# Decoder block with two FFNs, retention, sliding-window and cross attention

A Trainium2 kernel in Tile, and a series of changes to it. Each change is traced through the code, then its result is given.

The kernel turns every projection into a `Unit`, a list of steps over weight pieces that are loaded by `nc.sync` DMAs and split into a high and a low float32r half. Each product is three matmuls into an `acc` tile in PSUM, and the unit's `done` function reads that tile on the scalar and vector engines. Work outside the projections is queued with `later` and run between steps by `run_due`, in the order of a step counter `clock`. Activations live in 8 KiB `blk` tiles and 2 KiB `t2k` tiles of the `work` pool, and `cross` transposes a tile with 32x32 vector transposes and a round trip through DRAM. Tile orders conflicting accesses with semaphores (within a tile, two TensorE instructions get queue order only), and the `order` and `pin` helpers add program-order edges on the engines.

## The inputs

The reference program's inputs, by name, type and shape:

~~~text
x: float32 [1, 256, 2048]
mem: float32 [1, 256, 2048]
ffn1_norm: float32 [1, 2048]
ffn1_w_gate: float32 [1, 2048, 5632]
ffn1_w_up: float32 [1, 2048, 5632]
ffn1_w_down: float32 [1, 5632, 2048]
mix_norm: float32 [1, 2048]
w_in: float32 [1, 2048, 5376]
ret_gn_gain: float32 [1, 1024]
swa_sinks: float32 [1, 16]
w_out: float32 [1, 2048, 2048]
xa_norm: float32 [1, 2048]
mem_norm: float32 [1, 2048]
xa_wq: float32 [1, 2048, 2048]
xa_wkv: float32 [1, 2048, 4096]
xa_wo: float32 [1, 2048, 2048]
ffn2_norm: float32 [1, 2048]
ffn2_w_gate: float32 [1, 2048, 5632]
ffn2_w_up: float32 [1, 2048, 5632]
ffn2_w_down: float32 [1, 5632, 2048]
final_norm: float32 [2048]
~~~

## The kernel

This version passes the check below.

~~~python
import math
from contextlib import ExitStack
import numpy as np
import concourse.bass as bass
import concourse.tile as tile
from concourse import mybir
from concourse.masks import make_identity
from concourse._compat import with_exitstack
F32 = mybir.dt.float32
F32R = mybir.dt.float32r
AF = mybir.ActivationFunctionType
ALU = mybir.AluOpType
AX = mybir.AxisListType
P = 128
S = 256
D = 2048
DFF = 5632
KD = D // P
RH = 8
SH = 16
EPS = 1e-6
NEG = -3.0e38
C_COSR, C_SINR, C_COSS, C_SINS, C_MASK, C_END = 0, 256, 512, 640, 768, 1024
G_FFN1, G_MIX, G_XA, G_MEM, G_FFN2, G_GN = 0, 16, 32, 48, 64, 80
LOOKAHEAD = 3
TAIL = 4
WARM = 9
FIRST = 16
TURN = 6
SWA_EVERY = 5
@with_exitstack
def decoder_block(ctx: ExitStack, tc: tile.TileContext, a: dict, out: bass.AP):
    nc = tc.nc
    const = ctx.enter_context(tc.tile_pool(name="const", bufs=1))
    wpool = ctx.enter_context(tc.tile_pool(name="wpool", bufs=4))
    work = ctx.enter_context(tc.tile_pool(name="work", bufs=1))
    small = ctx.enter_context(tc.tile_pool(name="small", bufs=8))
    dram = ctx.enter_context(tc.tile_pool(name="dram", bufs=4, space=bass.MemoryType.DRAM))
    ps_acc = ctx.enter_context(tc.tile_pool(name="ps_acc", bufs=2, space=bass.MemoryType.PSUM))
    ps_tmp = ctx.enter_context(tc.tile_pool(name="ps_tmp", bufs=4, space=bass.MemoryType.PSUM))
    uid = [0]
    def nm(s):
        uid[0] += 1
        return f"{s}_{uid[0]}"
    def blk(dt=F32R):
        return work.tile([P, 4, 2, S], dt, tag="blk", name=nm("blk"), bufs=13)
    def t2k(dt=F32):
        return work.tile([P, 512], dt, tag="t2k", name=nm("t2k"), bufs=10)
    def tmp_ps(dt=F32):
        return ps_tmp.tile([P, 512], dt, tag="tmp", name=nm("tmp"))
    def sm(n, tag="sm"):
        return small.tile([P, n], F32, tag=tag, name=nm(tag))
    def copy(dst, src, **kw):
        return nc.scalar.activation(dst, src, AF.Copy, **kw)
    def halves(hi, lo, src):
        copy(hi, src)
        nc.vector.tensor_tensor(lo, src, hi, ALU.subtract)
    hT = [const.tile([P, 4, S], F32, tag=f"h{b}", name=f"h{b}") for b in range(4)]
    gains = const.tile([P, 88], F32, tag="gains", name="gains")
    ident = const.tile([P, P], F32, tag="ident", name="ident")
    identr = const.tile([P, P], F32R, tag="identr", name="identr")
    ctab = const.tile([P, C_END], F32, tag="ctab", name="ctab")
    sinks = const.tile([P, SH], F32, tag="sinks", name="sinks")
    mhalf = const.tile([P, 4], F32, tag="mhalf", name="mhalf")
    nc.scalar.dma_start(hT[0][:, :1, :], a["x"][:P, :1, :])
    nc.scalar.dma_start(gains, a["gains"])
    make_identity(nc, ident)
    nc.vector.memset(mhalf, -0.5)
    nc.vector.tensor_copy(identr, ident)
    ones = const.tile([P, P], F32, tag="ones", name="ones")
    nc.vector.memset(ones, 1.0)
    warm = tmp_ps()
    for _ in range(WARM):
        nc.tensor.matmul(warm[:, :P], ident, ident, start=True, stop=True)
    st = {}
    units = []
    tasks = []
    clock = [0]
    def later(delay, fn):
        tasks.append((clock[0] + delay, len(tasks), fn))
    def when(ready, delay, fn):
        def attempt():
            if ready():
                fn()
            else:
                later(1, attempt)
        later(delay, attempt)
    def order(after, ins):
        tc.add_manual_dep(
            ins, after.name,
            mybir.DependencyInfo(mybir.DependencyClass.NoSync, mybir.DependencyReason.DATA),
            reason="program order",
        )
    anchored = (mybir.EngineType.PE, mybir.EngineType.Activation, mybir.EngineType.DVE)
    seen = [0, {}]
    def look():
        known = nc.cur_bb.bb.instructions
        for ins in known[seen[0] :]:
            seen[1][ins.engine] = ins
        seen[0] = len(known)
        return dict(seen[1])
    def run(x):
        tasks.remove(x)
        last = look()
        at = seen[0]
        x[2]()
        for ins in nc.cur_bb.bb.instructions[at:]:
            if ins.engine in anchored and ins.engine in last:
                order(last[ins.engine], ins)
    def run_due():
        while True:
            due = [x for x in tasks if x[0] <= clock[0]]
            if not due:
                return
            run(min(due, key=lambda x: (x[0], x[1])))
    def run_until(ready):
        while not ready():
            run(min(tasks, key=lambda x: (x[0], x[1])))
    class Unit:
        def __init__(self, w, index, n, lhs, done, blocks, per_half=False, pair=False):
            self.w, self.n, self.lhs, self.done = w[2 * index : 2 * index + 2] if pair else w[index], n, lhs, done
            self.blocks, self.per_half, self.pair = list(blocks), per_half, pair
            self.then = None
            units.append(self)
        def steps(self):
            per = 1024 // self.n
            out = [
                (self, b, range(i * per, (i + 1) * per), b if self.pair else b * (4 // per) + i)
                for b in self.blocks
                for i in range(4 // per)
            ]
            return [x + (i == 0, i == len(out) - 1) for i, x in enumerate(out)]
    def together():
        units[-2].then = units[-1]
    def all_steps():
        out = []
        rest = list(units)
        while rest:
            u = rest.pop(0)
            x = u.steps()
            if u.then is None:
                out += x
            else:
                y = rest.pop(0).steps()
                nx, ny = (sum(z[1] == s[-1][1] for z in s) for s in (x, y))
                out += x[:-nx] + y[:-ny] + x[-nx:] + y[-ny:]
        return out
    def load(w, piece, count):
        wf = wpool.tile([P, 2, 1024], F32, tag="wf", name=nm("wf"), bufs=3)
        nc.sync.dma_start(wf[:, :count, :], w[piece : piece + count].rearrange("c p n -> p c n"))
        return [wf[:, i, :] for i in range(count)]
    def load_pair(w, piece):
        wf = wpool.tile([P, 2, 1024], F32, tag="wf", name=nm("wf"), bufs=3)
        nc.sync.dma_start(wf, w[:, piece].rearrange("f p n -> p f n"))
        v = wf.rearrange("p f (k n) -> p k f n", n=S)
        return [v[:, 2 * i : 2 * i + 2] for i in range(2)]
    def split(wf, n, parts, after=None):
        wh, wl = (wpool.tile([P, 1024], F32R, tag=x, name=nm(x)) for x in ("wh", "wl"))
        if len(wf.shape) == 4:
            dst = [x.rearrange("p (k f n) -> p k f n", k=2, f=2) for x in (wh, wl)]
            for i in range(parts):
                ks = slice(i * 2 // parts, (i + 1) * 2 // parts)
                halves(dst[0][:, ks], dst[1][:, ks], wf[:, ks])
                if after is not None:
                    after(i)
        else:
            for i in range(parts):
                cs = slice(i * 1024 // parts, (i + 1) * 1024 // parts)
                halves(wh[:, cs], wl[:, cs], wf[:, cs])
        return [x.rearrange("p (k n) -> p k n", n=n) for x in (wh, wl)]
    def pin(engines=None):
        prev = {}
        for ins in nc.cur_bb.bb.instructions:
            if engines is not None and ins.engine not in engines:
                continue
            if ins.engine in prev:
                order(prev[ins.engine], ins)
            prev[ins.engine] = ins
    def run_stream():
        steps = all_steps()
        steps[:FIRST] = [x for y in zip(steps[: FIRST // 2], steps[FIRST // 2 : FIRST]) for x in y]
        loaded = []
        for i in range(0, FIRST, 4):
            if i == 0:
                both, dst = [], []
                for u, _, _, piece, _, _ in steps[:2]:
                    wf = wpool.tile([P, 2, 1024], F32, tag="wf", name=nm("wf"), bufs=3)
                    v = wf.rearrange("p f (k n) -> p k f n", n=S)
                    dst.append(wf)
                    both.append([v[:, 2 * j : 2 * j + 2] for j in range(2)])
                src = [x[0].w[:, x[3]].rearrange("f p n -> p f n") for x in steps[:2]]
                for j, lo, hi in ((0, 0, S), (0, S, 2 * S), (1, 0, 2 * S), (0, 2 * S, 1024), (1, 2 * S, 1024)):
                    if j == 0 and lo > 0:
                        load_x(0, lo // S, hi // S)
                    nc.sync.dma_start(dst[j][:, :, lo:hi], src[j][:, :, lo:hi])
            else:
                load_x(i // 4, 0, 4)
                both = [load_pair(steps[i + j][0].w, steps[i + j][3]) for j in range(2)]
            loaded.extend(both[j][h] for h in range(2) for j in range(2))
        ready = {}
        nxt = [0]
        def prepare(upto):
            while nxt[0] < min(upto, len(steps)):
                at = nxt[0]
                if at == len(loaded):
                    u, piece = steps[at][0], steps[at][3]
                    if u.pair:
                        loaded.extend(load_pair(u.w, piece))
                        continue
                    two = at + 1 < len(steps) and steps[at + 1][0] is u and steps[at + 1][3] == piece + 1
                    loaded.extend(load(u.w, piece, 1 + two))
                if at == 0:
                    ready[at] = split(loaded[at], steps[at][0].n, 2, lambda k: n1.some(0, [hT[0][:, k : k + 1, :]], k))
                else:
                    ready[at] = split(loaded[at], steps[at][0].n, 2 if at < 4 else 1)
                nxt[0] += 1
        def by_tokens(u, acc, x, wh, wl, ks, t, first, last):
            ts = slice(t * P, (t + 1) * P)
            o = acc[:, t, : u.n]
            for i, k in enumerate(ks):
                three(
                    o, x[:, k, 0, ts], x[:, k, 1, ts], wh[:, i, :], wl[:, i, :],
                    first and i == 0, last and i == len(ks) - 1,
                )
        held = []
        for at, (u, b, ks, _, first, last) in enumerate(steps):
            if at < FIRST:
                prepare(at + 2 if at == 0 else at + 1)
                run_due()
                prepare(at + 2 if at < 8 else at + 1 + LOOKAHEAD)
            else:
                run_due()
                if at == FIRST:
                    pin()
                prepare(at + 1 + LOOKAHEAD)
            run_until(lambda: b in u.lhs)
            x = u.lhs[b]
            if first:
                u.acc = [ps_acc.tile([P, 2, 512], F32, tag="acc", name=nm("acc"))] * 2
                if u.per_half:
                    u.acc[1] = ps_acc.tile([P, 2, 512], F32, tag="acc", name=nm("acc"))
            wh, wl = ready.pop(at)
            if at == 0:
                for i, k in enumerate(ks):
                    for t in range(2):
                        by_tokens(u, u.acc[t], x, wh[:, i : i + 1, :], wl[:, i : i + 1, :], [k], t, first and i == 0, False)
            else:
                for t in range(2):
                    y = (u, u.acc[t], x, wh, wl, ks, t, first, last)
                    if u.per_half and t == 1 and at >= len(steps) - TAIL:
                        held.append(y)
                    else:
                        by_tokens(*y)
            clock[0] += 1
            if last:
                if u.per_half:
                    u.done(u.acc[0], 0)
                    for y in held:
                        by_tokens(*y)
                    u.done(u.acc[1], 1)
                else:
                    u.done(u.acc[0])
        run_until(lambda: not tasks)
        pin([mybir.EngineType.SP])
    def turn(src):
        tp = [tmp_ps() for _ in range(2)]
        for kk in range(4):
            for t in range(2):
                nc.tensor.transpose(
                    tp[kk // 2][:, (kk % 2) * S + t * P : (kk % 2) * S + (t + 1) * P], src(t, kk), ident
                )
        return tp
    def split_turned(tp, gcol):
        x = blk()
        for b in range(2):
            v = tp[b].rearrange("p (k s) -> p k s", k=2)
            if gcol is None:
                ks = slice(2 * b, 2 * b + 2)
                halves(x[:, ks, 0, :], x[:, ks, 1, :], v)
            else:
                gained(x[:, 2 * b : 2 * b + 2], v, gcol + 2 * b)
        return x
    def gained(x, v, gcol):
        for k in range(v.shape[1]):
            g = gains[:, gcol + k : gcol + k + 1]
            copy(x[:, k, 0, :], v[:, k, :], scale=g)
            nc.vector.scalar_tensor_tensor(x[:, k, 1, :], v[:, k, :], g, x[:, k, 0, :], ALU.mult, ALU.subtract)
    class Norm:
        def __init__(self, gcol, name, spread=True):
            self.gcol, self.spreads = gcol, spread
            self.blocks = {}
            self.rs = const.tile([P, 2], F32, tag=name, name=name)
            self.sums = self.rows = None
            self.left = 4
            self.ready = False
        def block(self, b, src):
            self.some(b, src, 0)
        def some(self, b, src, k):
            if b not in self.blocks:
                self.blocks[b] = blk()
            x = self.blocks[b]
            for v in src:
                gained(x[:, k : k + v.shape[1]], v, self.gcol + 4 * b + k)
                k += v.shape[1]
        def stat(self, src):
            for v in src:
                for k in range(0, v.shape[1], 2):
                    y = t2k()
                    nc.scalar.activation(y.rearrange("p (k s) -> p k s", k=2), v[:, k : k + 2, :], AF.Square)
                    if self.sums is None:
                        self.sums = y
                    else:
                        nc.vector.tensor_tensor(self.sums, self.sums, y, ALU.add)
            self.left -= 1
            if self.left == 0:
                later(2, self.finish)
        def finish(self):
            tp = tmp_ps()
            for t in range(2):
                for i in range(2):
                    at = i * S + t * P
                    nc.tensor.matmul(
                        tp[:, t : t + 1], self.sums[:, at : at + P], ones[:, :1], start=i == 0, stop=i == 1
                    )
            ms = sm(2, "ms")
            nc.vector.tensor_scalar(ms, tp[:, :2], 1.0 / D, EPS, ALU.mult, ALU.add)
            nc.gpsimd.tensor_tensor(self.rs, ms, mhalf[:, :2], ALU.pow)
            self.ready = True
            if self.spreads:
                later(3, self.spread)
        def spread(self):
            tp = tmp_ps()
            for t in range(2):
                rep = t2k()[:, :P]
                nc.vector.tensor_scalar(rep, ones, self.rs[:, t : t + 1], None, ALU.mult)
                nc.tensor.transpose(tp[:, t * P : (t + 1) * P], rep, ident)
            self.rows = work.tile([P, S], F32, tag="rows", name=nm("rows"), bufs=2)
            copy(self.rows, tp[:, :S])
        def scale(self, t):
            return self.rs[:, t : t + 1]
        def spread_over(self, x):
            run_until(lambda: self.rows is not None)
            r = self.rows.rearrange("p (o s) -> p o s", o=1).broadcast_to([P, 2, S])
            nc.vector.tensor_tensor(x, x, r, ALU.mult)
    def squares_of(x):
        return x if len(x.shape) == 4 else x.rearrange("p (q g j) -> p q g j", q=4, g=4)
    def cross(src, then, room=None, delay=TURN):
        out, boxes = [], []
        for i, v in enumerate(src):
            sq = t2k()
            nc.vector.transpose(sq.rearrange("p (g q j) -> p q g j", g=4, q=4), squares_of(v))
            box = dram.tile([P, 512], F32, tag="box", name=nm("box"))
            nc.gpsimd.dma_start(box, sq)
            boxes.append(box.rearrange("(i r) (g n) -> g r i n", i=4, g=4))
        for i, box in enumerate(boxes):
            dst = t2k() if room is None else room[i]
            for g in range(4):
                nc.gpsimd.dma_start(dst[32 * g : 32 * g + 32, :].rearrange("p (i n) -> p i n", i=4), box[g])
            out.append(dst.rearrange("p (i q j) -> p q i j", i=4, q=4))
        later(delay, lambda: then(out))
    def halves_of(out, x):
        for t in range(2):
            hi, lo = (x[:, :, c, t * P : (t + 1) * P].rearrange("p q (a j) -> p q a j", a=4) for c in range(2))
            halves(hi, lo, out[t])
        return x
    def three(o, ah, al, bh, bl, start, stop):
        nc.tensor.matmul(o, ah, bh, start=start, stop=False)
        nc.tensor.matmul(o, ah, bl, start=False, stop=False)
        nc.tensor.matmul(o, al, bh, start=False, stop=stop)
    def to_h(w, lhs, factor, blocks, norm=None, then=None):
        def done(acc, b):
            def add(out):
                for t in range(2):
                    v = hT[b][:, :, t * P : (t + 1) * P].rearrange("p q (a j) -> p q a j", a=4)
                    nc.vector.tensor_tensor(v, v, out[t], ALU.add)
                if norm is not None:
                    norm.block(b, [hT[b]])
                    norm.stat([hT[b]])
                if then is not None:
                    then(b)
            if factor == 1.0:
                cross([acc[:, t, :] for t in range(2)], add)
            else:
                s = [t2k() for _ in range(2)]
                for t in range(2):
                    copy(s[t], acc[:, t, :], scale=factor)
                cross(s, add, s)
        for b in range(4):
            Unit(w, b, 512, lhs, lambda acc, b=b: done(acc, b), blocks, pair=True)
    def ffn(norm, w_gate, w_up, down):
        gated = {}
        made = {}
        acts = {}
        def gate_done(b):
            def done(acc):
                assert norm.ready
                gated[b] = [t2k() for _ in range(2)]
                for t in range(2):
                    nc.scalar.activation(gated[b][t], acc[:, t, :], AF.Silu, scale=norm.scale(t))
            return done
        def up_done(b):
            def done(acc):
                s = gated.pop(b)
                for t in range(2):
                    nc.vector.scalar_tensor_tensor(s[t], acc[:, t, :], norm.scale(t), s[t], ALU.mult, ALU.mult)
                def made(out):
                    acts[b] = halves_of(out, blk())
                cross(s, made, s)
            return done
        for g, fbs in enumerate((range(0, 6), range(6, 11))):
            for b in fbs:
                Unit(w_gate, b, 512, norm.blocks, gate_done(b), range(4), pair=True)
                Unit(w_up, b, 512, norm.blocks, up_done(b), range(4), pair=True)
                if b == 0 and norm is not n1:
                    together()
            down(g, acts, fbs)
    n1 = Norm(G_FFN1, "n1", spread=False)
    for b in range(4):
        if b == 0:
            later(0, lambda: n1.some(0, [hT[0][:, 2:, :]], 2))
        else:
            later(4 * b - 1, lambda b=b: n1.block(b, [hT[b]]))
        later(4 * b + (b < 3), lambda b=b: n1.stat([hT[b]]))
    def load_x(b, lo, hi):
        nc.sync.dma_start(hT[b][:, lo:hi, :], a["x"][b * P : (b + 1) * P, lo:hi, :])
    def load_tables():
        nc.sync.dma_start(ctab, a["ctab"])
        nc.sync.dma_start(sinks, a["sinks"])
    later(24, load_tables)
    nmix = Norm(G_MIX, "nmix")
    def near_mix(b):
        if b == 0:
            st["dmat"] = blk(F32).rearrange("p k c s -> p (k c) s")
            nc.sync.dma_start(st["dmat"], a["dmat"].rearrange("p (n s) -> p n s", n=RH))
    def ffn1_down(g, acts, fbs):
        if g == 0:
            to_h(a["ffn1_w_down"], acts, 0.5, fbs)
        else:
            to_h(a["ffn1_w_down"], acts, 0.5, fbs, nmix, near_mix)
    ffn(n1, a["ffn1_w_gate"], a["ffn1_w_up"], ffn1_down)
    mixT = {}
    def rope(x, t, nh, dst):
        c, s1, s2 = (
            ctab[:, at + t * 64 : at + t * 64 + w].rearrange("p (o d) -> p o d", o=1).broadcast_to([P, nh, w])
            for at, w in ((C_COSS, 64), (C_SINS, 32), (C_SINS + 32, 32))
        )
        r = t2k()[:, : nh * 64].rearrange("p (n d) -> p n d", n=nh)
        nc.vector.tensor_tensor(r[:, :, :32], x[:, :, 32:], s1, ALU.mult)
        nc.vector.tensor_tensor(r[:, :, 32:], x[:, :, :32], s2, ALU.mult)
        nc.vector.tensor_tensor(x, x, c, ALU.mult)
        nc.vector.tensor_tensor(dst, x, r, ALU.add)
    def scaled(acc, t, n, norm):
        x = t2k()
        copy(x[:, :n], acc[:, t, :n], scale=norm.scale(t))
        return x
    def skv_done(acc):
        box = blk().rearrange("p k c s -> p (k c s)")
        st["k"] = box[:, :1024].rearrange("p (g c s) -> p g c s", g=2, c=2)
        st["v"] = box[:, 1024:1536].rearrange("p (t c d) -> p t c d", t=2, c=2)
        kd = []
        for t in range(2):
            x = scaled(acc, t, 256, nmix)
            halves(st["v"][:, t, 0, :], st["v"][:, t, 1, :], x[:, P:S])
            r = t2k()[:, :S].rearrange("p (g c d) -> p g c d", g=2, c=2)
            rope(x[:, :P].rearrange("p (g d) -> p g d", g=2), t, 2, r[:, :, 0, :])
            nc.vector.tensor_copy(r[:, :, 1, :], r[:, :, 0, :])
            kd.append(r)
        def turned():
            tp = tmp_ps()
            for g in range(2):
                for t in range(2):
                    nc.tensor.transpose(
                        tp[:, g * S + t * P : g * S + (t + 1) * P], kd[t][:, g, :, :].rearrange("p c d -> p (c d)"),
                        ident,
                    )
            halves(st["k"][:, :, 0, :], st["k"][:, :, 1, :], tp.rearrange("p (g s) -> p g s", g=2))
        later(4, turned)
    def swa_group(g, t, heads, q, probs):
        nh = len(heads)
        nkey = (t + 1) * P
        per = S // nkey
        s = t2k()
        sv3 = s.rearrange("p (n k) -> p n k", n=nh)
        mask = ctab[:, C_MASK + S - nkey : C_MASK + S].rearrange("p (o k) -> p o k", o=1).broadcast_to([P, per, nkey])
        for b in range(2):
            ps = tmp_ps().rearrange("p (n c k) -> p n c k", n=per, c=2)
            for n in range(per):
                nc.tensor.matmul(
                    ps[:, n, :, :], q[:, heads[b * per + n], t * P : (t + 1) * P], st["k"][:, g, :, :nkey],
                    start=True, stop=True,
                )
            sb = sv3[:, b * per : (b + 1) * per, :]
            nc.vector.scalar_tensor_tensor(sb, ps[:, :, 0, :], 64 ** -0.5, mask, ALU.mult, ALU.add)
            nc.vector.scalar_tensor_tensor(sb, ps[:, :, 1, :], 64 ** -0.5, sb, ALU.mult, ALU.add)
        h0 = g * 8 + heads[0]
        sk = sinks[:, h0 : h0 + nh]
        m, nmx, den, es = (sm(4, x)[:, :nh] for x in ("m", "nmx", "den", "es"))
        nc.vector.tensor_reduce(m, sv3, AX.X, ALU.max)
        nc.vector.tensor_tensor(m, m, sk, ALU.max)
        nc.vector.tensor_scalar(nmx, m, -1.0, None, ALU.mult)
        nc.vector.tensor_tensor(es, sk, m, ALU.subtract)
        for n in range(nh):
            nc.scalar.activation(sv3[:, n, :], sv3[:, n, :], AF.Exp, bias=nmx[:, n : n + 1], accum_out=den[:, n : n + 1])
        nc.scalar.activation(es, es, AF.Exp)
        nc.vector.tensor_tensor(den, den, es, ALU.add)
        nc.vector.reciprocal(den, den)
        nc.vector.tensor_tensor(
            sv3, sv3, den.rearrange("p (n o) -> p n o", o=1).broadcast_to([P, nh, nkey]), ALU.mult
        )
        def second():
            tp = tmp_ps()
            for n in range(4):
                nc.tensor.transpose(tp[:, n * P : (n + 1) * P], s[:, n * P : (n + 1) * P], ident)
            tv = tp.rearrange("p (n b s) -> p n b s", n=nh, b=t + 1)
            if not probs:
                if t == 0:
                    probs.append([t2k(F32R).rearrange("p (n s) -> p n s", n=4) for _ in range(2)])
                else:
                    x = blk().rearrange("p k c s -> p k (c s)").rearrange("p k (n s) -> p k n s", n=4)
                    probs.extend([x[:, 2 * kb, :, :], x[:, 2 * kb + 1, :, :]] for kb in range(2))
            ns = slice(heads[0] % 4, heads[0] % 4 + nh)
            for kb in range(t + 1):
                hi, lo = probs[kb]
                halves(hi[:, ns, :], lo[:, ns, :], tv[:, :, kb, :])
            if ns.stop == 4:
                later(3, lambda: swa_values(g, t, heads[-1] // 4, probs))
        later(5, second)
    def swa_values(g, t, u, probs):
        o = tmp_ps()
        for odd in range(2):
            od = o[:64, odd * S : (odd + 1) * S]
            for kb in range(t + 1):
                ph, pl = (x[:, odd::2, :] for x in probs[kb])
                vh, vl = (st["v"][:, kb, c, g * 64 : (g + 1) * 64] for c in range(2))
                three(od, vh, vl, ph, pl, kb == 0, kb == t)
        x = st["swa"][g][:, 2 * u : 2 * u + 2, :, t * P : (t + 1) * P]
        for odd in range(2):
            rows = slice(odd * 64, odd * 64 + 64)
            halves(x[rows, :, 0, :], x[rows, :, 1, :], o[:64, odd * S : (odd + 1) * S].rearrange("p (k s) -> p k s", k=2))
        st["swa_left"] -= 1
        if st["swa_left"] == 0:
            mixT[2], mixT[3] = st["swa"]
    def sq_done(g):
        def done(acc):
            if g == 0:
                st["swa"] = [blk() for _ in range(2)]
                st["swa_left"] = 8
            z = blk().rearrange("p k c s -> p (k c s)").rearrange("p (t n c d) -> p t n c d", t=2, n=8, c=2)
            q = blk().rearrange("p k c s -> p (k c) s")
            for t in range(2):
                x = scaled(acc, t, 512, nmix)
                r = t2k().rearrange("p (n d) -> p n d", n=8)
                rope(x.rearrange("p (n d) -> p n d", n=8), t, 8, r)
                halves(z[:, t, :, 0, :], z[:, t, :, 1, :], r)
            def turned(b):
                for n in (4 * b, 4 * b + 2):
                    tp = tmp_ps(F32R)
                    for i in range(2):
                        for t in range(2):
                            nc.tensor.transpose(
                                tp[:, i * S + t * P : i * S + (t + 1) * P],
                                z[:, t, n + i, :, :].rearrange("p c d -> p (c d)"), identr,
                            )
                    copy(q[:, n : n + 2, :], tp.rearrange("p (n s) -> p n s", n=2))
                probs = []
                for t, heads, p in (
                    (0, range(4 * b, 4 * b + 4), []),
                    (1, range(4 * b, 4 * b + 2), probs),
                    (1, range(4 * b + 2, 4 * b + 4), probs),
                ):
                    st["swa_at"] = max(st.get("swa_at", 0) + SWA_EVERY, clock[0] + 1)
                    later(st["swa_at"] - clock[0], lambda t=t, heads=tuple(heads), p=p: swa_group(g, t, heads, q, p))
            later(5, lambda: turned(0))
            later(6, lambda: turned(1))
        return done
    def rqk_done(g, which):
        def done(acc):
            def finish(out):
                if "rot" not in st:
                    st["rot"] = ctab[:, C_COSR : C_COSR + 512].rearrange("p (c s) -> p c s", c=2)
                    nmix.spread_over(st["rot"])
                if which == 0:
                    st["qk"] = blk(F32)
                qk = st["qk"]
                for t in range(2):
                    x = out[t]
                    cos, sin = (
                        st["rot"][:, c, t * P : (t + 1) * P].rearrange("p (o a j) -> p o a j", o=1, a=4)
                        .broadcast_to([P, 4, 4, 32]) for c in range(2)
                    )
                    r = squares_of(t2k())
                    nc.vector.tensor_tensor(r[:64], x[64:], sin[64:], ALU.mult)
                    nc.vector.tensor_tensor(r[64:], x[:64], sin[:64], ALU.mult)
                    nc.vector.tensor_tensor(x, x, cos, ALU.mult)
                    dst = qk[:, :, which, t * P : (t + 1) * P].rearrange("p q (a j) -> p q a j", a=4)
                    nc.vector.tensor_tensor(dst, x, r, ALU.add)
                if which == 1:
                    for i in range(4):
                        later(1 + i // 2, lambda i=i: ret_scores(g, i, qk))
            cross([acc[:, t, :] for t in range(2)], finish)
        return done
    def ret_scores(g, i, qk):
        ps = tmp_ps()
        nc.tensor.matmul(ps[:, :S], qk[:, i, 1, :P], qk[:, i, 0, :], start=True, stop=True)
        nc.tensor.matmul(ps[:, S : S + P], qk[:, i, 1, P:], qk[:, i, 0, P:], start=True, stop=True)
        sT = t2k()
        dm = st["dmat"][:, g * 4 + i, :]
        nc.vector.tensor_tensor(sT[:, :S], ps[:, :S], dm, ALU.mult)
        nc.vector.tensor_tensor(sT[:, S : S + P], ps[:, S : S + P], dm[:, :P], ALU.mult)
        st["sT", g, i] = sT
    def rv_done(g):
        def done(acc):
            v = [scaled(acc, t, 512, nmix) for t in range(2)]
            st["ret"] = v
            def half(t):
                o = tmp_ps()
                for i in range(4):
                    sT = st["sT", g, i]
                    cols = slice(i * P, (i + 1) * P)
                    if t == 0:
                        nc.tensor.matmul(o[:, cols], sT[:, :P], v[0][:, cols], start=True, stop=True)
                    else:
                        nc.tensor.matmul(o[:, cols], sT[:, P:S], v[0][:, cols], start=True, stop=False)
                        nc.tensor.matmul(o[:, cols], sT[:, S : S + P], v[1][:, cols], start=False, stop=True)
                mv = sm(8, "mv")
                rs = sm(4, "gnr")
                ve = sm(4, "gnv")
                for i in range(4):
                    bs = sm(6, "bs")
                    nc.vector.bn_stats(bs, o[:, i * P : (i + 1) * P])
                    nc.vector.bn_aggr(mv[:, 2 * i : 2 * i + 2], bs)
                mv3 = mv.rearrange("p (n c) -> p n c", c=2)
                nc.vector.tensor_scalar(ve, mv3[:, :, 1], EPS, None, ALU.add)
                nc.gpsimd.tensor_tensor(rs, ve, mhalf, ALU.pow)
                for i in range(4):
                    cols = slice(i * P, (i + 1) * P)
                    nc.vector.tensor_scalar(
                        v[t][:, cols], o[:, cols], mv[:, 2 * i : 2 * i + 1], rs[:, i : i + 1],
                        ALU.subtract, ALU.mult,
                    )
            later(4, lambda: half(1))
            later(5, lambda: half(0))
        return done
    def rg_done(g):
        def done(acc):
            ret = st["ret"]
            for t in range(2):
                sg = t2k()
                nc.scalar.activation(sg, acc[:, t, :], AF.Silu, scale=nmix.scale(t))
                nc.vector.tensor_tensor(ret[t], ret[t], sg, ALU.mult)
            def turned():
                tp = turn(lambda t, kk: ret[t][:, kk * P : (kk + 1) * P])
                mixT[g] = split_turned(tp, G_GN + 4 * g)
            later(3, turned)
        return done
    Unit(a["w_in_skv"], 0, 256, nmix.blocks, skv_done, range(4))
    for g in range(2):
        Unit(a["w_in_sq"], g, 512, nmix.blocks, sq_done(g), range(4))
        if g == 0:
            together()
    for g in range(2):
        for which in range(2):
            Unit(a["w_in_rqk"], which * 2 + g, 512, nmix.blocks, rqk_done(g, which), range(4), pair=True)
        Unit(a["w_in_rvg"], g, 512, nmix.blocks, rv_done(g), range(4))
        Unit(a["w_in_rvg"], 2 + g, 512, nmix.blocks, rg_done(g), range(4))
    nxa = Norm(G_XA, "nxa")
    nmem = Norm(G_MEM, "nmem")
    keys, vals, xo = {}, {}, {}
    def mem_block(b):
        m = [t2k().rearrange("p (k s) -> p k s", k=2) for _ in range(2)]
        for i in range(2):
            nc.sync.dma_start(m[i], a["mem"][b * P : (b + 1) * P, 2 * i : 2 * i + 2, :])
        def made():
            nmem.block(b, m)
            nmem.stat(m)
        later(3, made)
    def out_done(b):
        nxa.stat([hT[b]])
        if b == 0:
            for b in range(4):
                later(1 + 4 * b, lambda b=b: mem_block(b))
    to_h(a["w_out"], mixT, 1.0, (2, 3, 0, 1), None, out_done)
    def put_done(norm, dst, i, then=None):
        def done(acc):
            s = [scaled(acc, t, 512, norm) for t in range(2)]
            def made(out):
                dst[i] = halves_of(out, blk())
                if then is not None:
                    then()
            cross(s, made, s, TURN - 1)
        return done
    def v_done(i):
        def done(acc):
            v = blk().rearrange("p k c s -> p (k c s)").rearrange("p (c t n) -> p c t n", c=2, t=2)
            for t in range(2):
                copy(v[:, 0, t, :], acc[:, t, :], scale=nmem.scale(t))
                nc.vector.scalar_tensor_tensor(
                    v[:, 1, t, :], acc[:, t, :], nmem.scale(t), v[:, 0, t, :], ALU.mult, ALU.subtract
                )
            vals[i] = v
            if i == 2:
                for b in range(4):
                    later(2 + 2 * b, lambda b=b: nxa.block(b, [hT[b]]))
        return done
    for i in range(4):
        Unit(a["xa_wk"], i, 512, nmem.blocks, put_done(nmem, keys, i), range(4), pair=True)
    for i in range(4):
        Unit(a["xa_wv"], i, 512, nmem.blocks, v_done(i), range(4))
    xscale = 512 ** -0.5
    queries = {}
    def attend(i):
        q, k, v = queries[i], keys[i], vals[i]
        ps = tmp_ps()
        for t in range(2):
            ts = slice(t * P, (t + 1) * P)
            for d in range(4):
                three(
                    ps[:, t * S : (t + 1) * S], q[:, d, 0, ts], q[:, d, 1, ts], k[:, d, 0, :], k[:, d, 1, :],
                    d == 0, d == 3,
                )
        m, den = sm(2, "xm"), sm(2, "xden")
        p = t2k()
        nc.vector.tensor_reduce(m, ps.rearrange("p (t k) -> p t k", t=2), AX.X, ALU.max)
        nc.vector.tensor_scalar(m, m, -xscale, None, ALU.mult)
        for t in range(2):
            nc.scalar.activation(
                p[:, t * S : (t + 1) * S], ps[:, t * S : (t + 1) * S], AF.Exp,
                bias=m[:, t : t + 1], scale=xscale, accum_out=den[:, t : t + 1],
            )
        nc.vector.reciprocal(den, den)
        for t in range(2):
            ts = slice(t * S, (t + 1) * S)
            nc.vector.tensor_scalar(p[:, ts], p[:, ts], den[:, t : t + 1], None, ALU.mult)
        def probs():
            tq = tmp_ps()
            for mt in range(2):
                for t in range(2):
                    nc.tensor.transpose(
                        tq[:, mt * S + t * P : mt * S + (t + 1) * P], p[:, t * S + mt * P : t * S + (mt + 1) * P], ident
                    )
            ph, pl = (t2k(F32R) for _ in range(2))
            halves(ph, pl, tq)
            def values():
                o = [tmp_ps() for _ in range(2)]
                for d in range(4):
                    ds = slice(d * P, (d + 1) * P)
                    for mt in range(2):
                        ms = slice(mt * S, (mt + 1) * S)
                        three(
                            o[d // 2][:, (d % 2) * S : (d % 2) * S + S], v[:, 0, mt, ds], v[:, 1, mt, ds],
                            ph[:, ms], pl[:, ms], mt == 0, mt == 1,
                        )
                xo[i] = split_turned(o, None)
            later(1, values)
        later(2, probs)
    for i in range(4):
        Unit(a["xa_wq"], i, 512, nxa.blocks, put_done(nxa, queries, i, lambda i=i: attend(i)), range(4), pair=True)
    n2 = Norm(G_FFN2, "n2", spread=False)
    to_h(a["xa_wo"], xo, 1.0, range(4), n2, lambda b: begin_ffn2(b))
    units[-3].then, units[-4].then = None, units[-3]
    h = []
    parts = const.tile([P, 2, 5], F32, tag="parts", name="parts")
    frs = const.tile([P, 2], F32, tag="frs", name="frs")
    fgain = {}
    def turn_h(b):
        if b == 0:
            h.extend(blk(F32).rearrange("p k c s -> p (k c s)") for _ in range(2))
        def made(out):
            for t in range(2):
                copy(squares_of(h[t][:, b * 512 : (b + 1) * 512]), out[t])
        cross([hT[b][:, :, t * P : (t + 1) * P].rearrange("p q (a j) -> p q a j", a=4) for t in range(2)], made)
    def squares(part, src):
        junk = t2k()
        nc.scalar.activation(junk[:, : src.shape[-1]], src, AF.Square, accum_out=part)
    def ffn2_down(g, acts, fbs):
        for nb in range(4):
            if g == 0:
                Unit(a["ffn2_w_down"], nb, 512, acts, lambda acc, nb=nb: first_down(nb, acc), fbs)
            elif nb < 3:
                Unit(a["ffn2_w_down"], nb, 512, acts, lambda acc, nb=nb: last_down(nb, acc), fbs)
            else:
                Unit(a["ffn2_w_down"], nb, 512, acts, very_last, fbs, per_half=True)
    def add_down(acc, t, at, width, a0=0):
        hs = h[t][:, at : at + width]
        nc.vector.scalar_tensor_tensor(hs, acc[:, t, a0 : a0 + width], 0.5, hs, ALU.mult, ALU.add)
        return hs
    def first_down(nb, acc):
        for t in range(2):
            add_down(acc, t, nb * 512, 512)
    def last_down(nb, acc):
        for b in (2, 3) if nb == 2 else (nb,):
            fgain[b] = t2k()
            nc.sync.dma_start(fgain[b], a["final_norm"][:, b * 512 : (b + 1) * 512].broadcast_to([P, 512]))
        for t in range(2):
            hs = add_down(acc, t, nb * 512, 512)
            squares(parts[:, t, nb : nb + 1], hs)
            nc.vector.tensor_tensor(hs, hs, fgain[nb], ALU.mult)
    def very_last(acc, t):
        for c in range(2):
            hs = add_down(acc, t, 1536 + c * S, S, c * S)
            squares(parts[:, t, 3 + c : 4 + c], hs)
        rs = frs[:, t : t + 1]
        ms = sm(1, "ms")
        nc.vector.tensor_reduce(ms, parts[:, t, :], AX.X, ALU.add)
        nc.vector.tensor_scalar(ms, ms, 1.0 / D, EPS, ALU.mult, ALU.add)
        nc.gpsimd.tensor_tensor(rs, ms, mhalf[:, :1], ALU.pow)
        for b in (1, 0, 3, 2):
            o = t2k()
            hs = h[t][:, b * 512 : (b + 1) * 512]
            if b == 3:
                nc.vector.scalar_tensor_tensor(o, hs, rs, fgain[3], ALU.mult, ALU.mult)
            elif b == 1:
                nc.vector.tensor_scalar(o, hs, rs, None, ALU.mult)
            else:
                copy(o, hs, scale=rs)
            nc.sync.dma_start(out[t * P : (t + 1) * P, b * 512 : (b + 1) * 512], o)
    def begin_ffn2(b):
        if b == 3:
            for b in range(4):
                later(6 + 4 * b, lambda b=b: turn_h(b))
    ffn(n2, a["ffn2_w_gate"], a["ffn2_w_up"], ffn2_down)
    run_stream()
def _tables():
    f = np.float32
    pos = np.arange(S, dtype=f)
    cols = np.zeros((P, C_END), f)
    for d, cc, cs in ((128, C_COSR, C_SINR), (64, C_COSS, C_SINS)):
        inv = f(10000.0) ** (-np.arange(0, d, 2, dtype=f) / f(d))
        ang = pos[:, None] * inv[None, :]
        cos, sin = np.cos(ang), np.sin(ang)
        cos = np.concatenate([cos, cos], axis=1)
        if d == 128:
            cols[:, cc : cc + S] = cos.T
            cols[:, cs : cs + S] = np.concatenate([sin, -sin], axis=1).T
        else:
            sin = np.concatenate([-sin, sin], axis=1)
            cols[:, cc : cc + P] = np.concatenate([cos[:P], cos[P:]], axis=1)
            cols[:, cs : cs + P] = np.concatenate([sin[:P], sin[P:]], axis=1)
    q = np.arange(P)[:, None]
    k = np.arange(P)[None, :]
    cols[:, C_MASK : C_MASK + P] = np.where(k > q, 0.0, NEG)
    cols[:, C_MASK + P : C_MASK + S] = np.where(k <= q, 0.0, NEG)
    j = np.arange(P)[:, None].astype(np.float64)
    c = np.arange(S)[None, :].astype(np.float64)
    dmat = np.zeros((P, RH * S), f)
    for n in range(RH):
        lg = np.log1p(-np.exp2(-5.0 - n))
        dmat[:, n * S : (n + 1) * S] = np.where(c >= j, np.exp(np.maximum(c - j, 0.0) * lg), 0.0) * 128.0 ** -0.5
    return cols, dmat
def _pieces(w, n):
    k = 1024 // n
    return w.reshape(w.shape[0] // (k * P), k, P, w.shape[1] // n, n).transpose(3, 0, 2, 1, 4).reshape(
        w.shape[1] // n, -1, P, 1024
    )
def _turned(x):
    return x.T.reshape(4, 4, P, S).transpose(0, 2, 1, 3).reshape(4 * P, 4, S)
def kernel(**inputs):
    import concourse.bacc as _bacc
    from concourse.bass_utils import run_bass_kernel_spmd as _run
    x = {k: np.asarray(v) for k, v in inputs.items()}
    arrays = {
        "x": _turned(x["x"][0]),
        "mem": _turned(x["mem"][0]),
        "gains": np.concatenate(
            [x[n].reshape(-1, P) for n in ("ffn1_norm", "mix_norm", "xa_norm", "mem_norm", "ffn2_norm", "ret_gn_gain")]
        ).T,
        "sinks": np.broadcast_to(x["swa_sinks"].reshape(1, SH), (P, SH)),
        "final_norm": x["final_norm"].reshape(1, D),
    }
    arrays["ctab"], arrays["dmat"] = _tables()
    w = {n: x[n][0] for n in x if x[n].ndim == 3}
    for n in ("ffn1_w_gate", "ffn1_w_up", "ffn1_w_down", "w_out", "xa_wq", "xa_wo", "ffn2_w_gate", "ffn2_w_up"):
        arrays[n] = _pieces(w[n], 256)
    arrays["ffn2_w_down"] = _pieces(w["ffn2_w_down"], 512)
    arrays["w_in_rqk"] = _pieces(w["w_in"][:, :2048], 256)
    arrays["w_in_rvg"] = _pieces(w["w_in"][:, 2048:4096], 512)
    arrays["w_in_sq"] = _pieces(w["w_in"][:, 4096:5120], 512)
    arrays["w_in_skv"] = _pieces(w["w_in"][:, 5120:], 256)
    arrays["xa_wk"] = _pieces(w["xa_wkv"][:, :D], 256)
    arrays["xa_wv"] = _pieces(w["xa_wkv"][:, D:], 512)
    arrays = {f"in_{k}": np.ascontiguousarray(v) for k, v in arrays.items()}
    nc = _bacc.Bacc("TRN2", target_bir_lowering=False, num_devices=1)
    aps = {
        k[3:]: nc.dram_tensor(k, v.shape, mybir.dt.from_np(v.dtype), kind="ExternalInput").ap()
        for k, v in arrays.items()
    }
    out = nc.dram_tensor("out", (S, D), F32, kind="ExternalOutput").ap()
    with tile.TileContext(nc) as tc:
        decoder_block(tc, aps, out)
    r = _run(nc, [arrays], core_ids=[0])
    return r.results[0]["out"].reshape(1, S, D)
~~~

## The check

Each version is built for the chip and then run in the instruction-level simulator with its race detector on. The run must end, and the outputs must be finite and agree with the reference within bounds. A version can fail by a data race (a PSUM bank conflict among them), a semaphore race, a deadlock, NaN or inf, wrong values, a read of memory that it has not written, or a refusal by the build. The simulator fills memory that was never written with NaN and refuses most reads of bytes that still belong to an earlier tile. Tile gives a tile its slot at its first write; tiles of one tag take their slots in the order in which the code first writes them, while other ready work may be reordered; a deadlock over slots is found when the kernel is built.

## Change 1, to the kernel above

~~~diff
--- before.py
+++ after.py
@@ -648,10 +648,18 @@
                 sg = t2k()
                 nc.scalar.activation(sg, acc[:, t, :], AF.Silu, scale=nmix.scale(t))
                 nc.vector.tensor_tensor(ret[t], ret[t], sg, ALU.mult)
-            def turned():
-                tp = turn(lambda t, kk: ret[t][:, kk * P : (kk + 1) * P])
-                mixT[g] = split_turned(tp, G_GN + 4 * g)
-            later(3, turned)
+            def turned(out):
+                x = blk()
+                for t in range(2):
+                    for k in range(4):
+                        hi, lo = (
+                            x[:, k, c, t * P : (t + 1) * P].rearrange("p (a j) -> p a j", a=4) for c in range(2)
+                        )
+                        g1 = gains[:, G_GN + 4 * g + k : G_GN + 4 * g + k + 1]
+                        copy(hi, out[t][:, k], scale=g1)
+                        nc.vector.scalar_tensor_tensor(lo, out[t][:, k], g1, hi, ALU.mult, ALU.subtract)
+                mixT[g] = x
+            cross(ret, turned)
         return done
     Unit(a["w_in_skv"], 0, 256, nmix.blocks, skv_done, range(4))
     for g in range(2):
@@ -663,23 +671,33 @@
             Unit(a["w_in_rqk"], which * 2 + g, 512, nmix.blocks, rqk_done(g, which), range(4), pair=True)
         Unit(a["w_in_rvg"], g, 512, nmix.blocks, rv_done(g), range(4))
         Unit(a["w_in_rvg"], 2 + g, 512, nmix.blocks, rg_done(g), range(4))
-    nxa = Norm(G_XA, "nxa")
-    nmem = Norm(G_MEM, "nmem")
+    nxa = Norm(G_XA, "nxa", 4)
+    nmem = Norm(G_MEM, "nmem", 4)
     keys, vals, xo = {}, {}, {}
     def mem_block(b):
-        m = [t2k().rearrange("p (k s) -> p k s", k=2) for _ in range(2)]
-        for i in range(2):
-            nc.sync.dma_start(m[i], a["mem"][b * P : (b + 1) * P, 2 * i : 2 * i + 2, :])
+        if b % 2 == 0:
+            st["mem"] = blk(F32).rearrange("p k c s -> p (k c) s")
+        m = st["mem"][:, 4 * (b % 2) : 4 * (b % 2) + 4, :]
+        nc.sync.dma_start(m, a["mem"][b * P : (b + 1) * P])
         def made():
-            nmem.block(b, m)
-            nmem.stat(m)
+            nmem.block(b, [m])
+            nmem.stat([m])
         later(3, made)
     def out_done(b):
         nxa.stat([hT[b]])
         if b == 0:
             for b in range(4):
                 later(1 + 4 * b, lambda b=b: mem_block(b))
-    to_h(a["w_out"], mixT, 1.0, (2, 3, 0, 1), None, out_done)
+    to_h(a["w_out"], mixT, 1.0, (0, 2, 3, 1), None, out_done)
+    units[-4].then = units[-3]
+    def k_done(i):
+        put = put_done(nmem, keys, i)
+        def done(acc):
+            put(acc)
+            if i == 0:
+                for b in range(4):
+                    later(2 + 3 * b, lambda b=b: nxa.block(b, [hT[b]]))
+        return done
     def put_done(norm, dst, i, then=None):
         def done(acc):
             s = [scaled(acc, t, 512, norm) for t in range(2)]
~~~

The change sends `ret` through `cross` instead of PE transposes, loads `mem` into `blk` tiles, passes 4 as `spread` for two norms, and reorders and interleaves the `w_out` units. Two things are to be checked: whether the `t2k` tiles of `cross(ret, turned)` get slots without a circular wait, and whether thirteen `blk` slots cover `st["mem"]` beside the live `mixT` and `nmem.blocks` tiles.

`rg_done` runs at clocks 316 and 348. At 316 the live `t2k` tiles are the two of `ret` and one `s` from the `swa_group` at clock 312; the `st["sT", g, i]` tiles had their last readers in `half` at 312 and 313. Two `sg`, two `sq` and two `dst` tiles bring the sum to nine of ten slots even if none is freed meanwhile, and at 348 the same sum is eight. Until `turned` reads `dst` at 322, `second` and `swa_group` at 317 add two `probs` tiles and one `s`, which makes six live at most. The crosses of the two interleaved units, at 362 and 364, need eight together. No first write has to wait for a tile whose last access stands later in the code, so no circle forms.

From clock 348 on, `nmix.blocks`, `st["dmat"]` and the box of `skv_done` have no readers left. `out_done(0)` runs at 368, so `st["mem"]` tiles are first written at 369 and 377, and `nmem.block` makes tiles at 372, 376, 380 and 384. The last step on `mixT` is 379. Even with its four tiles still held at 384, one `mem` and four `nmem.blocks` tiles bring the sum to nine of thirteen slots. `nmem.finish` follows at 386, before the first `put_done` reads `nmem.scale` at 388.

`turned` assigns `mixT[1]` at 354, and the interleaved units first use it at step 360. The 4 only counts as true in `if self.spreads:`.

Verdict: it passes the check.

Result: the version passed the check.

## Change 2, to the kernel above

~~~diff
--- before.py
+++ after.py
@@ -414,13 +414,13 @@
                 if b == 0 and norm is not n1:
                     together()
             down(g, acts, fbs)
-    n1 = Norm(G_FFN1, "n1", spread=False)
+    n1 = Norm(G_FFN1, "n1", 2)
     for b in range(4):
         if b == 0:
             later(0, lambda: n1.some(0, [hT[0][:, 2:, :]], 2))
         else:
             later(4 * b - 1, lambda b=b: n1.block(b, [hT[b]]))
-        later(4 * b + (b < 3), lambda b=b: n1.stat([hT[b]]))
+        later(4 * b + 2 * (b < 3), lambda b=b: n1.stat([hT[b]]))
     def load_x(b, lo, hi):
         nc.sync.dma_start(hT[b][:, lo:hi, :], a["x"][b * P : (b + 1) * P, lo:hi, :])
     def load_tables():
~~~

The change passes 2 instead of `False` as the `spread` argument of `n1` and runs the `n1.stat` calls of the first three blocks one step later. Two things are to be checked: whether `n1.finish` runs after all four `stat` calls and before the assertion in `gate_done`, and whether the added `n1.rows` tile gives its `rows` slot back for the later norms.

The four `stat` calls are now due at clocks 2, 6, 10 and 12, since `2 * (b < 3)` is zero for the last block. The call at 12 brings `self.left` to 0, and `later(2, self.finish)` makes `finish` due at 14. The first 16 steps alternate the gate and up units, so the gate unit ends with step 14. `run_due` at the start of that step runs `finish`, which sets `self.ready`, and `gate_done` asserts it afterwards, at clock 15.

The `rows` tag has two slots. The 2 counts as true in `if self.spreads:`, so `spread` runs at 17 and `copy(self.rows, tp[:, :S])` writes `n1.rows`. `spread_over` is called on `nmix` alone, so that copy is the only access of `n1.rows` and its slot is free after it. Only `nmix.rows` is held for a later reader, which leaves one slot for the others in turn.

The two `rep` tiles of `spread` join two `s` and two `sq` tiles of the first `cross`: six of ten `t2k` slots.

Verdict: it passes the check.

Result: the version passed the check.

## Change 3, to the kernel above

~~~diff
--- before.py
+++ after.py
@@ -45,7 +45,7 @@
     def blk(dt=F32R):
         return work.tile([P, 4, 2, S], dt, tag="blk", name=nm("blk"), bufs=13)
     def t2k(dt=F32):
-        return work.tile([P, 512], dt, tag="t2k", name=nm("t2k"), bufs=10)
+        return work.tile([P, 512], dt, tag="t2k", name=nm("t2k"), bufs=14)
     def tmp_ps(dt=F32):
         return ps_tmp.tile([P, 512], dt, tag="tmp", name=nm("tmp"))
     def sm(n, tag="sm"):
~~~

The change raises the number of slots of the `t2k` tag in the `work` pool from 10 to 14. Two things are to be checked: whether the four added 2 KiB slots fit in each SBUF partition beside the `const`, `wpool`, `work` and `small` tiles, and whether every `t2k` slot is reused only after the last access of its earlier tile.

A `blk` tile holds 4 * 2 * 256 fp32 values per partition, 8 KiB, and its 13 slots take 104 KiB. A `t2k` tile holds 512 values, 2 KiB, and 14 slots take 28 KiB. The two `rows` slots add 2 KiB. All of this is the `work` pool.

`const` and `wpool` are opened before it. In `const`, the four `hT` tiles take 16 KiB, `ctab` 4 KiB, `ident`, `identr` and `ones` 1.5 KiB together, and `gains` 352 bytes. In `wpool`, three `wf` slots take 24 KiB, and four slots each of `wh` and `wl` take 32 KiB. The sum with `work` is about 211.8 KiB. The Trainium skill, page "SBUF — State Buffer", gives about 208 KiB usable per partition on trn2 once the DMA-descriptor scratch is set aside. `work` does not fit behind the other two, even before `small` is counted.

Slot reuse is not what breaks: Tile's release of a slot depends on every access of the earlier tile, whatever the slot count. The build cannot place the `work` pool.

Verdict: the build refuses it.

Result: the version was refused by the build.

~~~text
ValueError: Not enough space for pool "work" with 134 kb per partition, max_allocated=0 in MemoryType.SB. There was 129.65625 kb per partition left
  Pool allocated at kernel.py:36
  line 889, in kernel: decoder_block(tc, aps, out)
~~~

## Change 4, on top of change 1

~~~diff
--- before.py
+++ after.py
@@ -45,7 +45,7 @@
     def blk(dt=F32R):
         return work.tile([P, 4, 2, S], dt, tag="blk", name=nm("blk"), bufs=13)
     def t2k(dt=F32):
-        return work.tile([P, 512], dt, tag="t2k", name=nm("t2k"), bufs=10)
+        return work.tile([P, 512], dt, tag="t2k", name=nm("t2k"), bufs=14)
     def tmp_ps(dt=F32):
         return ps_tmp.tile([P, 512], dt, tag="tmp", name=nm("tmp"))
     def sm(n, tag="sm"):
@@ -523,7 +523,7 @@
                 hi, lo = probs[kb]
                 halves(hi[:, ns, :], lo[:, ns, :], tv[:, :, kb, :])
             if ns.stop == 4:
-                later(3, lambda: swa_values(g, t, heads[-1] // 4, probs))
+                later(4, lambda: swa_values(g, t, heads[-1] // 4, probs))
         later(5, second)
     def swa_values(g, t, u, probs):
         o = tmp_ps()
@@ -596,7 +596,7 @@
                     nc.vector.tensor_tensor(dst, x, r, ALU.add)
                 if which == 1:
                     for i in range(4):
-                        later(1 + i // 2, lambda i=i: ret_scores(g, i, qk))
+                        later(4 + i // 2, lambda i=i: ret_scores(g, i, qk))
             cross([acc[:, t, :] for t in range(2)], finish)
         return done
     def ret_scores(g, i, qk):
@@ -648,18 +648,10 @@
                 sg = t2k()
                 nc.scalar.activation(sg, acc[:, t, :], AF.Silu, scale=nmix.scale(t))
                 nc.vector.tensor_tensor(ret[t], ret[t], sg, ALU.mult)
-            def turned(out):
-                x = blk()
-                for t in range(2):
-                    for k in range(4):
-                        hi, lo = (
-                            x[:, k, c, t * P : (t + 1) * P].rearrange("p (a j) -> p a j", a=4) for c in range(2)
-                        )
-                        g1 = gains[:, G_GN + 4 * g + k : G_GN + 4 * g + k + 1]
-                        copy(hi, out[t][:, k], scale=g1)
-                        nc.vector.scalar_tensor_tensor(lo, out[t][:, k], g1, hi, ALU.mult, ALU.subtract)
-                mixT[g] = x
-            cross(ret, turned)
+            def turned():
+                tp = turn(lambda t, kk: ret[t][:, kk * P : (kk + 1) * P])
+                mixT[g] = split_turned(tp, G_GN + 4 * g)
+            later(3, turned)
         return done
     Unit(a["w_in_skv"], 0, 256, nmix.blocks, skv_done, range(4))
     for g in range(2):
@@ -688,8 +680,7 @@
         if b == 0:
             for b in range(4):
                 later(1 + 4 * b, lambda b=b: mem_block(b))
-    to_h(a["w_out"], mixT, 1.0, (0, 2, 3, 1), None, out_done)
-    units[-4].then = units[-3]
+    to_h(a["w_out"], mixT, 1.0, (2, 3, 0, 1), None, out_done)
     def k_done(i):
         put = put_done(nmem, keys, i)
         def done(acc):
~~~

The change gives `t2k` 14 slots, delays `swa_values` and `ret_scores`, and restores both the PE transposes in `rg_done` and the earlier, uninterleaved `w_out` order. Two things are to be checked: whether every `st["sT", g, i]` is made before `half` in `rv_done` reads it, and whether the SBUF pools with the enlarged `t2k` fit in a partition.

Let C be the clock at which the `which == 1` unit of `rqk_done` ends. Its `cross` makes `finish` due at C + 6, and `later(4 + i // 2, ...)` puts `ret_scores` at C + 10 for heads 0 and 1 and at C + 11 for heads 2 and 3. The next unit has four blocks of two steps, so `rv_done` runs at C + 8, `half(1)` at C + 12 and `half(0)` at C + 13. All four `st["sT", g, i]` entries exist one step before the first read, so this place holds.

The `work` pool now needs 13 `blk` slots of 8 KiB, 14 `t2k` slots of 2 KiB and two `rows` slots of 1 KiB: 104 + 28 + 2 KiB. Opened earlier are `wpool`, with 24 KiB of `wf` and 32 KiB of `wh` and `wl`, and `const`, with 16 KiB of `hT`, 4 KiB of `ctab` and nearly 2 KiB of identities, `ones` and `gains`. That is almost 212 KiB, while the Trainium skill, page "SBUF — State Buffer", leaves about 208 KiB usable. The `work` pool cannot be placed.

Verdict: the build refuses it.

Result: the version was refused by the build.

~~~text
ValueError: Not enough space for pool "work" with 134 kb per partition, max_allocated=0 in MemoryType.SB. There was 129.65625 kb per partition left
  Pool allocated at kernel.py:36
  line 898, in kernel: decoder_block(tc, aps, out)
~~~
